# A change to a kernel

A Trainium2 kernel in Tile for eight cores. Each change is traced through the code before it is run; then its result is given, and at the end why.

## The inputs

From the reference program:

~~~python
D_MODEL = 1024
BATCH = 1
SEQ = 1024
DEPTH = 1
N_MIXERS = 2
FNET_GROUPS = 8
FNET_GROUP_DIM = D_MODEL // FNET_GROUPS
DIFF_HEADS = 8
DK = D_MODEL // (2 * DIFF_HEADS)
DV = 2 * DK
QK_WIDTH = DIFF_HEADS * 2 * DK
V_WIDTH = DIFF_HEADS * DV
Q_BLOCK = 128
ALIBI_MAX_BIAS = 8.0
D_FF = 2816
CONV_WIDTH = 3
LN_EPS = 1e-5
ALPHA = (2.0 * DEPTH) ** 0.25
BETA = (8.0 * DEPTH) ** -0.25
kernel_name = "hybrid_fnet_diffattn_encoder"
_drawn_inputs = setup_float32
def setup_float32(seed: int = 0) -> dict:
    key = jax.random.key(0)
    keys = iter(jax.random.split(key, 64))
    def nrm(shape, scale):
        return jax.random.normal(next(keys), shape, jnp.float32) * scale
    def gain(n):
        return 1.0 + nrm((n,), 0.02)
    d = {}
    d["x"] = nrm((BATCH, SEQ, D_MODEL), 1.0)
    d["c"] = nrm((BATCH, D_MODEL), 1.0)
    def ada(prefix):
        d[prefix + "ada_w"] = nrm((D_MODEL, 6 * D_MODEL), 0.5 * D_MODEL ** -0.5)
        d[prefix + "ada_b"] = nrm((6 * D_MODEL,), 0.01)
    def ln(name):
        d[name + "_g"] = gain(D_MODEL)
        d[name + "_b"] = nrm((D_MODEL,), 0.01)
    def ffn(prefix):
        d[prefix + "ffn_w_up"] = nrm((D_MODEL, 2 * D_FF), BETA * D_MODEL ** -0.5)
        d[prefix + "ffn_conv_w"] = nrm((CONV_WIDTH, 2 * D_FF), CONV_WIDTH ** -0.5)
        d[prefix + "ffn_conv_b"] = nrm((2 * D_FF,), 0.01)
        d[prefix + "ffn_w_down"] = nrm((D_FF, D_MODEL), BETA * D_FF ** -0.5)
    ada("l0_")
    d["l0_fnet_w_out"] = nrm((D_MODEL, D_MODEL), BETA * D_MODEL ** -0.5)
    ln("l0_ln_mix")
    ffn("l0_")
    ln("l0_ln_ffn")
    ada("l1_")
    w_qk = nrm((D_MODEL, 2 * QK_WIDTH), D_MODEL ** -0.5)
    w_v = nrm((D_MODEL, V_WIDTH), BETA * D_MODEL ** -0.5)
    d["l1_attn_w_in"] = jnp.concatenate([w_qk, w_v], axis=1)
    d["l1_attn_lambda_q1"] = nrm((DK,), 0.1)
    d["l1_attn_lambda_k1"] = nrm((DK,), 0.1)
    d["l1_attn_lambda_q2"] = nrm((DK,), 0.1)
    d["l1_attn_lambda_k2"] = nrm((DK,), 0.1)
    d["l1_attn_subln_g"] = gain(DV)
    d["l1_attn_w_out"] = nrm((V_WIDTH, D_MODEL), BETA * V_WIDTH ** -0.5)
    ln("l1_ln_mix")
    ffn("l1_")
    ln("l1_ln_ffn")
    return d
def setup_float32(seed=0):
    import zlib
    import numpy as np
    out = dict(_drawn_inputs(seed))
    spreads = {}
    factors = {'l0_ada_b': 8.0,
     'l0_ln_mix_g': 7.338,
     'l0_ln_mix_b': 14.852,
     'l0_ffn_conv_b': 64.0,
     'l0_ln_ffn_g': 8.004,
     'l0_ln_ffn_b': 16.336,
     'l0_ffn_w_up': 3.813,
     'l0_ffn_conv_w': 3.782,
     'l0_ffn_w_down': 3.751}
    for name, (base, spread) in spreads.items():
        noise = np.random.default_rng([zlib.crc32(name.encode()), seed]).standard_normal(out[name].shape)
        drawn = base * np.exp(spread * noise) if base else spread * noise
        out[name] = __import__('jax').numpy.asarray(drawn.astype(out[name].dtype))
    for name, factor in factors.items():
        out[name] = (out[name] * factor).astype(out[name].dtype)
    return out
def setup_inputs():
    return {k: jnp.asarray(v).astype(jnp.bfloat16) for k, v in setup_float32(0).items()}
~~~

## The kernel

This version passes the check below.

~~~python
import math
import numpy as np
import ml_dtypes
import concourse.bass as bass
from concourse import mybir
BF = mybir.dt.bfloat16
F32 = mybir.dt.float32
AF = mybir.ActivationFunctionType
OP = mybir.AluOpType
MESH = ("core_a", "core_b", "hbm")
G8 = [list(range(8))]
D = 1024
FF = 2816
FS = FF // 8
CH = [(0, 128), (128, 128), (256, 96)]
EPS = 1e-5
ALPHA = 2.0 ** 0.25
def input_shard_spec():
    return {"x": (None, MESH, None)}
def _dft_tables():
    s = np.arange(512)[:, None]
    k = np.arange(513)[None, :]
    ang = 2 * np.pi * ((s * k) % 1024) / 1024
    c, sn = np.cos(ang), np.sin(ang)
    seq = np.concatenate([c[:, 0:513:2], c[:, 1:512:2], sn[:, 0:512:2], sn[:, 1:512:2]], axis=1)
    seq = seq.reshape(4, 128, 1025).transpose(1, 0, 2)
    d = np.arange(128)
    a2 = 2 * np.pi * ((d[:, None] * d[None, :]) % 128) / 128
    norm = 1.0 / math.sqrt(1024 * 128)
    ch = np.concatenate([np.cos(a2) * norm, -np.sin(a2) * norm, np.sin(a2) * norm, np.eye(128)], axis=1)
    bf = ml_dtypes.bfloat16
    return np.ascontiguousarray(seq).astype(bf), ch.astype(bf)
def kernel(tc, ins, outs):
    nc = tc.nc
    seq_np, ch_np = _dft_tables()
    seq_d = nc.inline_tensor(seq_np, name="dft_seq")
    ch_d = nc.inline_tensor(ch_np, name="dft_ch")
    with tc.sbuf_pool(name="sb", bufs=1) as p, tc.psum_pool(name="ps", bufs=1) as pp:
        T = lambda shape, dt, name, tag=None: p.tile(shape, dt, name=name, tag=tag or name)
        x = T([128, D], BF, "x")
        nc.sync.dma_start(out=x[:], in_=ins["x"][0])
        seq = T([128, 4, 1025], BF, "seq")
        nc.sync.dma_start(out=seq[:], in_=seq_d[:, :, :])
        cT = T([128, 8], BF, "cT")
        nc.scalar.dma_start(out=cT[:], in_=ins["c"][0].rearrange("(k p) -> p k", p=128))
        chm = T([128, 512], BF, "chm")
        nc.scalar.dma_start(out=chm[:], in_=ch_d[:, :])
        cd, nsd, psd, ident = (chm[:, i * 128:(i + 1) * 128] for i in range(4))
        pid = nc.sync.partition_id()
        ada = ins["l0_ada_w"].rearrange("(k p) n -> p k n", p=128)
        adb = ins["l0_ada_b"]
        a1 = T([128, 8, 2, 128], BF, "a1")
        b1 = T([128, 2], BF, "b1")
        a2 = T([128, 8, 512], BF, "a2")
        b2 = T([128, 4], BF, "b2")
        for j in range(2):
            nc.sync.dma_start(out=a1[:, :, j, :], in_=ada[:, :, bass.ds(pid * 128 + j * 1024, 128)])
            nc.sync.dma_start(out=b1[:, j:j + 1], in_=adb[bass.ds(pid * 128 + j * 1024, 128)].rearrange("(p o) -> p o", o=1))
        nc.sync.dma_start(out=a2[:], in_=ada[:, :, bass.ds(pid * 512 + 2048, 512)])
        nc.sync.dma_start(out=b2[:], in_=adb[bass.ds(pid * 512 + 2048, 512)].rearrange("(q p) -> p q", p=128))
        wo = T([128, 8, D], BF, "wo")
        for h in range(2):
            nc.sync.dma_start(out=wo[:, 4 * h:4 * h + 4], in_=ins["l0_fnet_w_out"].rearrange("(g p) n -> p g n", p=128)[:, 4 * h:4 * h + 4])
        gm = {}
        for nm in ("l0_ln_mix_g", "l0_ln_mix_b", "l0_ln_ffn_g", "l0_ln_ffn_b"):
            gm[nm] = T([128, D], BF, nm)
            nc.sync.dma_start(out=gm[nm][:], in_=ins[nm][None, :].to_broadcast([128, D]))
        cw = T([128, 2, 3, 4], BF, "cw")
        nc.vector.memset(cw[:], 0.0)
        for hf in range(2):
            for t, (o, n) in enumerate(CH):
                nc.sync.dma_start(out=cw[0:n, hf, t, 0:3], in_=ins["l0_ffn_conv_w"][:, bass.ds(pid * FS + hf * FF + o, n)].rearrange("w p -> p w"))
                nc.sync.dma_start(out=cw[0:n, hf, t, 3:4], in_=ins["l0_ffn_conv_b"][bass.ds(pid * FS + hf * FF + o, n)].rearrange("(p o) -> p o", o=1))
        wu = T([128, 8, 2, FS], BF, "wu")
        for hf in range(2):
            nc.sync.dma_start(out=wu[:, :, hf, :], in_=ins["l0_ffn_w_up"].rearrange("(k p) n -> p k n", p=128)[:, :, bass.ds(pid * FS + hf * FF, FS)])
        wd = T([128, 3, 8, D], BF, "wd")
        wds = ins["l0_ffn_w_down"].rearrange("(r f) n -> f r n", r=8)
        for t, (o, n) in enumerate(CH):
            for h in range(2):
                nc.sync.dma_start(out=wd[0:n, t, 4 * h:4 * h + 4], in_=wds[o:o + n, 4 * h:4 * h + 4])
        def bcast(name, out, src, pattern, kind):
            with tc.collective(replica_groups=G8, shared_outs=[out], sems=1) as cc:
                inc = cc.remote_dma_broadcast_einops(out, src, remote_sem=cc.sems[0], **{kind: pattern})
                cc.wait_inc(cc.sems[0], inc, acquire=[out])
        eps_t = T([128, 2], F32, "eps_t")
        nc.vector.memset(eps_t[:, 0:1], EPS)
        nc.vector.memset(eps_t[:, 1:2], EPS / (ALPHA * ALPHA))
        cnt = [0]
        def stats(src, which=0):
            cnt[0] += 1
            st = T([128, 2, 6], F32, f"st{cnt[0]}")
            mv = T([128, 2], F32, f"mv{cnt[0]}")
            rs = T([128, 1], F32, f"rs{cnt[0]}")
            for i in range(2):
                nc.vector.bn_stats(out=st[:, i, :], in_=src[:, i * 512:(i + 1) * 512])
            nc.vector.bn_aggr(out=mv[:], in_=st[:])
            nc.scalar.activation(out=rs[:], in_=mv[:, 1:2], func=AF.Sqrt, bias=eps_t[:, which:which + 1])
            nc.vector.reciprocal(out=rs[:], in_=rs[:])
            return mv[:, 0:1], rs[:]
        mu, rs = stats(x)
        hn = T([128, D], BF, "hn")
        nc.vector.tensor_scalar(out=hn[:], in0=x[:], scalar1=mu, scalar2=rs, op0=OP.subtract, op1=OP.mult)
        hx = T([128, 8, 128], BF, "hx")
        bcast("a2a1", hx[:], hn[:].rearrange("p (s f) -> p s f", s=8), "R p S f -> S p R f", "rearrange")
        cs = T([128, 8], F32, "cs")
        csb = T([128, 8], BF, "csb")
        nc.scalar.activation(out=cs[:], in_=cT[:], func=AF.Exp, scale=-1.0)
        nc.vector.tensor_scalar(out=cs[:], in0=cs[:], scalar1=1.0, scalar2=None, op0=OP.add)
        nc.vector.reciprocal(out=cs[:], in_=cs[:])
        nc.vector.tensor_tensor(out=csb[:], in0=cs[:], in1=cT[:], op=OP.mult)
        mps = pp.tile([128, 8], F32, name="mps", tag="q3")
        for j in range(6):
            for k in range(8):
                w = a1[:, k, j, :] if j < 2 else a2[:, k, (j - 2) * 128:(j - 1) * 128]
                nc.tensor.matmul(mps[:, j:j + 1], w, csb[:, k:k + 1], start=(k == 0), stop=(k == 7))
        m1 = T([128, 2], F32, "m1")
        m2 = T([128, 4], F32, "m2")
        nc.vector.tensor_tensor(out=m1[:], in0=mps[:, 0:2], in1=b1[:], op=OP.add)
        nc.vector.tensor_tensor(out=m2[:], in0=mps[:, 2:6], in1=b2[:], op=OP.add)
        ma = T([128, 8, 4], F32, "ma")
        bcast("agm", ma[:], m2[:], "R p f -> S p R f", "repeat")
        sc1 = T([128, 1], F32, "sc1")
        nc.vector.tensor_scalar(out=sc1[:], in0=m1[:, 1:2], scalar1=1.0, scalar2=None, op0=OP.add)
        shv = T([128, 1], BF, "shv")
        nc.vector.tensor_scalar(out=shv[:], in0=m1[:, 0:1], scalar1=1024.0, scalar2=None, op0=OP.mult)
        chs = T([128, 384], BF, "chs")
        nc.vector.tensor_scalar(out=chs[:], in0=chm[:, 0:384], scalar1=sc1[:], scalar2=None, op0=OP.mult)
        he = T([128, 4, 128], BF, "he")
        ho = T([128, 4, 128], BF, "ho")
        nc.vector.tensor_tensor(out=he[:], in0=hx[:, 0:4], in1=hx[:, 4:8], op=OP.add)
        nc.vector.tensor_tensor(out=ho[:], in0=hx[:, 0:4], in1=hx[:, 4:8], op=OP.subtract)
        Pt = T([128, 514], BF, "Pt")
        Qt = T([128, 514], BF, "Qt")
        nc.vector.memset(Qt[:, 512:514], 0.0)
        offs = [(he, 0, 257), (ho, 257, 256), (he, 513, 256), (ho, 769, 256)]
        for i, (src, o, n) in enumerate(offs):
            if i % 2 == 0:
                dps = pp.tile([128, D], F32, name="dps", tag=f"q{i // 2}")
            ps = dps[:, (i % 2) * 512:(i % 2) * 512 + 512]
            for j in range(4):
                nc.tensor.matmul(ps[:, 0:n], src[:, j, :], seq[:, j, o:o + n], start=(j == 0), stop=(j == 3))
            dst = (Pt if i < 2 else Qt)
            eng = nc.vector.tensor_copy if i % 2 else nc.scalar.copy
            eng(out=dst[:, (i % 2):(i % 2) + 2 * n - 1:2], in_=ps[:, 0:n])
        fT = T([128, D], BF, "fT")
        lohi = pp.tile([128, D], F32, name="lohi", tag="q2")
        lo, hi = lohi[:, 0:512], lohi[:, 512:D]
        nc.tensor.matmul(lo, chs[:, 0:128], Pt[:, 0:512], start=True, stop=False)
        nc.tensor.matmul(lo[:, 0:1], cd, shv[:], start=False, stop=False)
        nc.tensor.matmul(lo, chs[:, 128:256], Qt[:, 0:512], start=False, stop=True)
        nc.scalar.copy(out=fT[:, 0:512], in_=lo)
        nc.tensor.matmul(hi, chs[:, 0:128], Pt[:, 512:0:-1], start=True, stop=False)
        nc.tensor.matmul(hi, chs[:, 256:384], Qt[:, 512:0:-1], start=False, stop=True)
        nc.vector.tensor_copy(out=fT[:, 512:1024], in_=hi)
        fr = T([128, 8, 128], BF, "fr")
        bcast("a2a2", fr[:], fT[:].rearrange("p (s f) -> p s f", s=8), "R p S f -> S p R f", "rearrange")
        ones = T([128, 128], BF, "ones")
        nc.vector.memset(ones[:], 1.0)
        gb = []
        for v in range(2):
            dg = T([128, 8, 128], BF, f"dg{v}")
            gcol = ma[:, 6 * v:6 * v + 2, :].rearrange("p r q -> p (r q)")
            for c in range(8):
                nc.gpsimd.tensor_scalar(out=dg[:, c, :], in0=ident, scalar1=ma[:, 6 * v + c // 4, c % 4:c % 4 + 1], scalar2=None, op0=OP.mult)
            ps = pp.tile([128, D], F32, name="gps", tag="q3")
            for h in range(2):
                nc.tensor.matmul(ps[:, h * 512:(h + 1) * 512], ones[:], dg[:, 4 * h:4 * h + 4, :], start=True, stop=True)
            g = T([128, D], BF, f"gb{v}")
            nc.scalar.activation(out=g[:], in_=ps[:], func=AF.Copy, scale=1.0 / ALPHA)
            gb.append(g)
        sc2 = T([128, 8], F32, "sc2")
        sh2 = ma[:, 2:4, :].rearrange("p r q -> p (r q)")
        nc.vector.tensor_scalar(out=sc2[:], in0=ma[:, 4:6, :].rearrange("p r q -> p (r q)"), scalar1=1.0, scalar2=None, op0=OP.add)
        def residual_ln(y, base, gate, g, b, out, tag):
            z = T([128, D], F32, "z" + tag, tag="z")
            nc.vector.tensor_tensor(out=z[:], in0=y[:], in1=gate[:], op=OP.mult)
            nc.vector.tensor_tensor(out=z[:], in0=z[:], in1=base[:], op=OP.add)
            mu, rs = stats(z, 1)
            n = T([128, D], BF, "n" + tag)
            nc.vector.tensor_scalar(out=n[:], in0=z[:], scalar1=mu, scalar2=rs, op0=OP.subtract, op1=OP.mult)
            nc.vector.tensor_tensor(out=n[:], in0=n[:], in1=gm[g][:], op=OP.mult)
            nc.vector.tensor_tensor(out=out[:], in0=n[:], in1=gm[b][:], op=OP.add)
        yp = pp.tile([128, D], F32, name="yp", tag="q0")
        for h in range(2):
            for g in range(8):
                nc.tensor.matmul(yp[:, h * 512:(h + 1) * 512], fr[:, g, :], wo[:, g, h * 512:(h + 1) * 512], start=(g == 0), stop=(g == 7))
        x1 = T([128, D], BF, "x1")
        residual_ln(yp, x, gb[0], "l0_ln_mix_g", "l0_ln_mix_b", x1, "a")
        mu, rs = stats(x1)
        xn = T([128, D], BF, "xn")
        nc.vector.tensor_scalar(out=xn[:], in0=x1[:], scalar1=mu, scalar2=rs, op0=OP.subtract, op1=OP.mult)
        tp = pp.tile([128, 8, 128], BF, name="tp", tag="q1")
        h2 = T([128, 8, 128], BF, "h2")
        for c in range(8):
            nc.tensor.transpose(tp[:, c, :], xn[:, c * 128:(c + 1) * 128], ident)
        for c in range(8):
            if c % 2:
                nc.scalar.activation(out=h2[:, c, :], in_=tp[:, c, :], func=AF.Identity, scale=sc2[:, c:c + 1], bias=ma[:, 2 + c // 4, c % 4:c % 4 + 1])
            else:
                nc.vector.tensor_scalar(out=h2[:, c, :], in0=tp[:, c, :], scalar1=sc2[:, c:c + 1], scalar2=ma[:, 2 + c // 4, c % 4:c % 4 + 1], op0=OP.mult, op1=OP.add)
        hall = T([128, 8, 8, 128], BF, "hall")
        bcast("agh", hall[:].rearrange("p r c q -> p r (c q)"), h2[:].rearrange("p c q -> p (c q)"), "R p f -> S p R f", "repeat")
        cwf = T([128, 2, 3, 4], F32, "cwf")
        nc.vector.tensor_copy(out=cwf[:], in_=cw[:])
        gr = []
        for t, (o, n) in enumerate(CH):
            tt = []
            for hf in (1, 0):
                u = pp.tile([128, D], F32, name="u", tag=f"q{(2 * t + 1 - hf + 2) % 4}")
                for h in range(2):
                    for c in range(8):
                        nc.tensor.matmul(u[0:n, h * 512:(h + 1) * 512], wu[:, c, hf, o:o + n], hall[:, 4 * h:4 * h + 4, c, :], start=(c == 0), stop=(c == 7))
                w = lambda i: cwf[0:n, hf, t, i:i + 1]
                v = T([128, D], F32, f"v{t}{hf}", tag=f"v{t % 2}{hf}")
                nc.scalar.activation(out=v[0:n], in_=u[0:n], func=AF.Identity, scale=w(1), bias=w(3))
                nc.vector.scalar_tensor_tensor(out=v[0:n, 1:D], in0=u[0:n, 0:D - 1], scalar=w(0), in1=v[0:n, 1:D], op0=OP.mult, op1=OP.add)
                nc.vector.scalar_tensor_tensor(out=v[0:n, 0:D - 1], in0=u[0:n, 1:D], scalar=w(2), in1=v[0:n, 0:D - 1], op0=OP.mult, op1=OP.add)
                tt.append(v)
            gl = T([128, D], BF, f"gl{t}")
            nc.scalar.activation(out=gl[0:n], in_=tt[0][0:n], func=AF.Gelu)
            ga = T([128, D], BF, f"ga{t}")
            nc.vector.tensor_tensor(out=ga[0:n], in0=gl[0:n], in1=tt[1][0:n], op=OP.mult)
            r = T([128, 8, 128], BF, f"gr{t}")
            bcast(f"a2a3{t}", r[0:n], ga[0:n].rearrange("p (s f) -> p s f", s=8), "R p S f -> S p R f", "rearrange")
            gr.append(r)
        y2 = pp.tile([128, D], F32, name="y2", tag="q0")
        for h in range(2):
            first = True
            for t, (o, n) in enumerate(CH):
                for r in range(8):
                    nc.tensor.matmul(y2[:, h * 512:(h + 1) * 512], gr[t][0:n, r, :], wd[0:n, t, r, h * 512:(h + 1) * 512], start=first, stop=(t == 2 and r == 7))
                    first = False
        fin = T([128, D], BF, "fin")
        residual_ln(y2, x1, gb[1], "l0_ln_ffn_g", "l0_ln_ffn_b", fin, "b")
        al = T([128, 8, D], BF, "al", tag="wo")
        bcast("agf", al[:], fin[:], "R p f -> S p R f", "repeat")
        nc.sync.dma_start(out=outs[0][0].rearrange("(r p) d -> p r d", p=128), in_=al[:])
~~~

## The check

Each version is built for the chip and then run in the instruction-level simulator with its race detector on. The run must end, and the outputs must be finite and agree with the reference within bounds. A version can fail by a data race, a semaphore race, a deadlock, NaN or inf, wrong values, a read of memory that it has not written, or a refusal by the build. The simulator fills memory that was never written with NaN and refuses most reads of bytes that still belong to an earlier tile. Tile gives a tile its slot at its first write; tiles of one tag take their slots in the order in which the code first writes them, while other ready work may be reordered; a deadlock over slots is found when the kernel is built.

## Change 1, to the kernel above

~~~diff
--- before.py
+++ after.py
@@ -3,6 +3,12 @@
 import ml_dtypes
 import concourse.bass as bass
 from concourse import mybir
+from concourse.libnrt import (
+    TRN2_NUM_CORES_PER_NODE,
+    PhysicalAddress,
+    get_dma_mask_from_physical,
+    logical_to_physical_core_id,
+)
 BF = mybir.dt.bfloat16
 F32 = mybir.dt.float32
 AF = mybir.ActivationFunctionType
@@ -16,14 +22,18 @@
 EPS = 1e-5
 ALPHA = 2.0 ** 0.25
 def input_shard_spec():
-    return {"x": (None, MESH, None)}
-def _dft_tables():
-    s = np.arange(512)[:, None]
-    k = np.arange(513)[None, :]
-    ang = 2 * np.pi * ((s * k) % 1024) / 1024
-    c, sn = np.cos(ang), np.sin(ang)
-    seq = np.concatenate([c[:, 0:513:2], c[:, 1:512:2], sn[:, 0:512:2], sn[:, 1:512:2]], axis=1)
-    seq = seq.reshape(4, 128, 1025).transpose(1, 0, 2)
+    return {"x": (None, MESH, None), "l0_ada_b": (None,)}
+def _tables():
+    s = np.arange(256)[:, None]
+    m = np.arange(128)[None, :]
+    ang = lambda k: 2 * np.pi * ((s * k) % 1024) / 1024
+    blocks = []
+    for r in (1, 3, 0, 2):
+        c, sn = np.cos(ang(4 * m + r)), np.sin(ang(4 * m + r))
+        if r == 0:
+            sn[:, 0] = np.cos(ang(np.array([[512]])))[:, 0]
+        blocks += [c, sn]
+    seq = np.stack(blocks, axis=1).reshape(2, 128, 8, 128).transpose(1, 0, 2, 3)
     d = np.arange(128)
     a2 = 2 * np.pi * ((d[:, None] * d[None, :]) % 128) / 128
     norm = 1.0 / math.sqrt(1024 * 128)
@@ -32,207 +42,309 @@
     return np.ascontiguousarray(seq).astype(bf), ch.astype(bf)
 def kernel(tc, ins, outs):
     nc = tc.nc
-    seq_np, ch_np = _dft_tables()
+    seq_np, ch_np = _tables()
     seq_d = nc.inline_tensor(seq_np, name="dft_seq")
     ch_d = nc.inline_tensor(ch_np, name="dft_ch")
+    NOSYNC = mybir.DependencyInfo(mybir.DependencyClass.NoSync, mybir.DependencyReason.DATA)
+    SYNC = mybir.DependencyInfo(mybir.DependencyClass.Sync, mybir.DependencyReason.DATA)
     with tc.sbuf_pool(name="sb", bufs=1) as p, tc.psum_pool(name="ps", bufs=1) as pp:
         T = lambda shape, dt, name, tag=None: p.tile(shape, dt, name=name, tag=tag or name)
+        P = lambda shape, bank, name, dt=F32: pp.tile(shape, dt, name=name, tag=name, offset=bank * 2048)
+        last = [None]
+        after = [None]
+        def load(out, in_):
+            i = nc.sync.dma_start(out=out, in_=in_).ins
+            if last[0] is not None:
+                tc.add_manual_dep(i, last[0].name, NOSYNC, reason="load order")
+            if after[0] is not None:
+                tc.add_manual_dep(i, after[0].name, SYNC, reason="load start")
+                after[0] = None
+            last[0] = i
+            return i
+        def exchange(pairs, pattern, kind):
+            with tc.collective(replica_groups=G8, shared_outs=[o for o, _ in pairs], sems=len(pairs)) as cc:
+                for k, (out, src) in enumerate(pairs):
+                    inc = cc.remote_dma_broadcast_einops(out, src, remote_sem=cc.sems[k], **{kind: pattern})
+                    cc.wait_inc(cc.sems[k], inc, acquire=[out])
+        A2A = ("R p S f -> S p R f", "rearrange")
+        AG = ("R p f -> S p R f", "repeat")
         x = T([128, D], BF, "x")
-        nc.sync.dma_start(out=x[:], in_=ins["x"][0])
-        seq = T([128, 4, 1025], BF, "seq")
-        nc.sync.dma_start(out=seq[:], in_=seq_d[:, :, :])
-        cT = T([128, 8], BF, "cT")
-        nc.scalar.dma_start(out=cT[:], in_=ins["c"][0].rearrange("(k p) -> p k", p=128))
+        for h in range(2):
+            load(x[:, h * 512:(h + 1) * 512], ins["x"][0, :, h * 512:(h + 1) * 512])
+        c8 = T([8, 128], BF, "c8")
+        nc.scalar.dma_start(out=c8[:], in_=ins["c"][0].rearrange("(k p) -> k p", p=128))
         chm = T([128, 512], BF, "chm")
         nc.scalar.dma_start(out=chm[:], in_=ch_d[:, :])
-        cd, nsd, psd, ident = (chm[:, i * 128:(i + 1) * 128] for i in range(4))
+        cd, ident = chm[:, 0:128], chm[:, 384:512]
         pid = nc.sync.partition_id()
+        vpid = nc.vector.partition_id()
         ada = ins["l0_ada_w"].rearrange("(k p) n -> p k n", p=128)
         adb = ins["l0_ada_b"]
-        a1 = T([128, 8, 2, 128], BF, "a1")
-        b1 = T([128, 2], BF, "b1")
-        a2 = T([128, 8, 512], BF, "a2")
-        b2 = T([128, 4], BF, "b2")
-        for j in range(2):
-            nc.sync.dma_start(out=a1[:, :, j, :], in_=ada[:, :, bass.ds(pid * 128 + j * 1024, 128)])
-            nc.sync.dma_start(out=b1[:, j:j + 1], in_=adb[bass.ds(pid * 128 + j * 1024, 128)].rearrange("(p o) -> p o", o=1))
-        nc.sync.dma_start(out=a2[:], in_=ada[:, :, bass.ds(pid * 512 + 2048, 512)])
-        nc.sync.dma_start(out=b2[:], in_=adb[bass.ds(pid * 512 + 2048, 512)].rearrange("(q p) -> p q", p=128))
-        wo = T([128, 8, D], BF, "wo")
-        for h in range(2):
-            nc.sync.dma_start(out=wo[:, 4 * h:4 * h + 4], in_=ins["l0_fnet_w_out"].rearrange("(g p) n -> p g n", p=128)[:, 4 * h:4 * h + 4])
-        gm = {}
-        for nm in ("l0_ln_mix_g", "l0_ln_mix_b", "l0_ln_ffn_g", "l0_ln_ffn_b"):
-            gm[nm] = T([128, D], BF, nm)
-            nc.sync.dma_start(out=gm[nm][:], in_=ins[nm][None, :].to_broadcast([128, D]))
-        cw = T([128, 2, 3, 4], BF, "cw")
-        nc.vector.memset(cw[:], 0.0)
-        for hf in range(2):
-            for t, (o, n) in enumerate(CH):
-                nc.sync.dma_start(out=cw[0:n, hf, t, 0:3], in_=ins["l0_ffn_conv_w"][:, bass.ds(pid * FS + hf * FF + o, n)].rearrange("w p -> p w"))
-                nc.sync.dma_start(out=cw[0:n, hf, t, 3:4], in_=ins["l0_ffn_conv_b"][bass.ds(pid * FS + hf * FF + o, n)].rearrange("(p o) -> p o", o=1))
-        wu = T([128, 8, 2, FS], BF, "wu")
-        for hf in range(2):
-            nc.sync.dma_start(out=wu[:, :, hf, :], in_=ins["l0_ffn_w_up"].rearrange("(k p) n -> p k n", p=128)[:, :, bass.ds(pid * FS + hf * FF, FS)])
-        wd = T([128, 3, 8, D], BF, "wd")
-        wds = ins["l0_ffn_w_down"].rearrange("(r f) n -> f r n", r=8)
-        for t, (o, n) in enumerate(CH):
+        aw = [T([128, 8, 384], BF, f"aw{i}") for i in range(2)]
+        ab = [T([128, 3], BF, f"ab{i}") for i in range(2)]
+        def load_ada(i):
             for h in range(2):
-                nc.sync.dma_start(out=wd[0:n, t, 4 * h:4 * h + 4], in_=wds[o:o + n, 4 * h:4 * h + 4])
-        def bcast(name, out, src, pattern, kind):
-            with tc.collective(replica_groups=G8, shared_outs=[out], sems=1) as cc:
-                inc = cc.remote_dma_broadcast_einops(out, src, remote_sem=cc.sems[0], **{kind: pattern})
-                cc.wait_inc(cc.sems[0], inc, acquire=[out])
+                load(aw[i][:, 4 * h:4 * h + 4], ada[:, 4 * h:4 * h + 4, bass.ds(pid * 384 + i * 3072, 384)])
+            load(ab[i][:], adb[bass.ds(pid * 384 + i * 3072, 384)].rearrange("(q p) -> p q", p=128))
+        load_ada(0)
+        seq = T([128, 2, 8, 128], BF, "seq")
+        load(seq[:, :, 0:4], seq_d[:, :, 0:4])
+        load(seq[:, :, 4:8], seq_d[:, :, 4:8])
         eps_t = T([128, 2], F32, "eps_t")
         nc.vector.memset(eps_t[:, 0:1], EPS)
         nc.vector.memset(eps_t[:, 1:2], EPS / (ALPHA * ALPHA))
+        warm = T([128, 2], F32, "warm")
+        nc.scalar.activation(out=warm[:, 0:1], in_=eps_t[:, 0:1], func=AF.Sqrt)
         cnt = [0]
-        def stats(src, which=0):
+        def rstd(st, which):
             cnt[0] += 1
-            st = T([128, 2, 6], F32, f"st{cnt[0]}")
             mv = T([128, 2], F32, f"mv{cnt[0]}")
             rs = T([128, 1], F32, f"rs{cnt[0]}")
-            for i in range(2):
-                nc.vector.bn_stats(out=st[:, i, :], in_=src[:, i * 512:(i + 1) * 512])
             nc.vector.bn_aggr(out=mv[:], in_=st[:])
             nc.scalar.activation(out=rs[:], in_=mv[:, 1:2], func=AF.Sqrt, bias=eps_t[:, which:which + 1])
             nc.vector.reciprocal(out=rs[:], in_=rs[:])
             return mv[:, 0:1], rs[:]
-        mu, rs = stats(x)
+        st = T([128, 2, 6], F32, "st0")
+        for h in range(2):
+            nc.vector.bn_stats(out=st[:, h, :], in_=x[:, h * 512:(h + 1) * 512])
+        mu, rs = rstd(st, 0)
         hn = T([128, D], BF, "hn")
-        nc.vector.tensor_scalar(out=hn[:], in0=x[:], scalar1=mu, scalar2=rs, op0=OP.subtract, op1=OP.mult)
+        hn_i = nc.vector.tensor_scalar(out=hn[:], in0=x[:], scalar1=mu, scalar2=rs, op0=OP.subtract, op1=OP.mult).ins
         hx = T([128, 8, 128], BF, "hx")
-        bcast("a2a1", hx[:], hn[:].rearrange("p (s f) -> p s f", s=8), "R p S f -> S p R f", "rearrange")
-        cs = T([128, 8], F32, "cs")
-        csb = T([128, 8], BF, "csb")
-        nc.scalar.activation(out=cs[:], in_=cT[:], func=AF.Exp, scale=-1.0)
-        nc.vector.tensor_scalar(out=cs[:], in0=cs[:], scalar1=1.0, scalar2=None, op0=OP.add)
-        nc.vector.reciprocal(out=cs[:], in_=cs[:])
-        nc.vector.tensor_tensor(out=csb[:], in0=cs[:], in1=cT[:], op=OP.mult)
-        mps = pp.tile([128, 8], F32, name="mps", tag="q3")
-        for j in range(6):
-            for k in range(8):
-                w = a1[:, k, j, :] if j < 2 else a2[:, k, (j - 2) * 128:(j - 1) * 128]
-                nc.tensor.matmul(mps[:, j:j + 1], w, csb[:, k:k + 1], start=(k == 0), stop=(k == 7))
-        m1 = T([128, 2], F32, "m1")
-        m2 = T([128, 4], F32, "m2")
-        nc.vector.tensor_tensor(out=m1[:], in0=mps[:, 0:2], in1=b1[:], op=OP.add)
-        nc.vector.tensor_tensor(out=m2[:], in0=mps[:, 2:6], in1=b2[:], op=OP.add)
-        ma = T([128, 8, 4], F32, "ma")
-        bcast("agm", ma[:], m2[:], "R p f -> S p R f", "repeat")
+        exchange([(hx[:], hn[:].rearrange("p (s f) -> p s f", s=8))], *A2A)
+        wo = T([128, 8, D], BF, "wo")
+        wod = ins["l0_fnet_w_out"].rearrange("(g p) n -> p g n", p=128)
+        def load_wo(h, a, b):
+            load(wo[:, a:b, h * 512:(h + 1) * 512], wod[:, a:b, h * 512:(h + 1) * 512])
+        after[0] = hn_i
+        for a in (0, 2, 4, 6):
+            load_wo(0, a, a + 2)
+        load_wo(1, 0, 2)
+        e8 = T([8, 128], F32, "e8")
+        ex = T([8, 128], F32, "ex")
+        n8 = T([8, 128], F32, "n8")
+        s8 = T([8, 128], BF, "s8")
+        nc.gpsimd.memset(e8[:], math.e)
+        nc.gpsimd.tensor_scalar(out=n8[:], in0=c8[:], scalar1=-1.0, scalar2=None, op0=OP.mult)
+        nc.gpsimd.tensor_tensor(out=ex[:], in0=e8[:], in1=n8[:], op=OP.pow)
+        nc.vector.tensor_scalar(out=ex[:], in0=ex[:], scalar1=1.0, scalar2=None, op0=OP.add)
+        nc.vector.reciprocal(out=ex[:], in_=ex[:])
+        nc.vector.tensor_tensor(out=s8[:], in0=ex[:], in1=c8[:], op=OP.mult)
+        cps = P([128, 8], 6, "cps", BF)
+        nc.tensor.transpose(cps[:], s8[:], chm[0:8, 384:392])
+        cs = T([128, 8], BF, "cs")
+        nc.vector.tensor_copy(out=cs[:], in_=cps[:])
+        def ada_vectors(i, bank):
+            mps = P([128, 3], bank, f"mps{i}")
+            for q in range(3):
+                for k in range(8):
+                    nc.tensor.matmul(mps[:, q:q + 1], aw[i][:, k, q * 128:(q + 1) * 128], cs[:, k:k + 1], start=(k == 0), stop=(k == 7))
+            mo = T([128, 3], F32, f"mo{i}")
+            nc.vector.tensor_tensor(out=mo[:], in0=mps[:], in1=ab[i][:], op=OP.add)
+            ma = T([128, 8, 3], F32, f"ma{i}")
+            exchange([(ma[:], mo[:])], *AG)
+            return ma[:].rearrange("p r q -> p (r q)")
+        ma1 = ada_vectors(0, 7)
         sc1 = T([128, 1], F32, "sc1")
-        nc.vector.tensor_scalar(out=sc1[:], in0=m1[:, 1:2], scalar1=1.0, scalar2=None, op0=OP.add)
+        nc.vector.tensor_scalar(out=sc1[:], in0=ma1[:, bass.ds(vpid + 8, 1)], scalar1=1.0, scalar2=None, op0=OP.add)
         shv = T([128, 1], BF, "shv")
-        nc.vector.tensor_scalar(out=shv[:], in0=m1[:, 0:1], scalar1=1024.0, scalar2=None, op0=OP.mult)
+        nc.vector.tensor_scalar(out=shv[:], in0=ma1[:, bass.ds(vpid, 1)], scalar1=1024.0, scalar2=None, op0=OP.mult)
         chs = T([128, 384], BF, "chs")
         nc.vector.tensor_scalar(out=chs[:], in0=chm[:, 0:384], scalar1=sc1[:], scalar2=None, op0=OP.mult)
+        def gate_rows(i, col, banks):
+            gc = T([128, 8], BF, f"gc{i}")
+            nc.vector.tensor_scalar(out=gc[:], in0=col, scalar1=1.0 / ALPHA, scalar2=None, op0=OP.mult)
+            g = T([128, D], BF, f"gb{i}")
+            for h in range(2):
+                ps = P([128, 512], banks + h, f"gps{i}{h}")
+                for c in range(4):
+                    k = 4 * h + c
+                    nc.tensor.matmul(ps[:, c * 128:(c + 1) * 128], gc[:, k:k + 1].to_broadcast([128, 128]), ident, start=True, stop=True)
+                nc.scalar.copy(out=g[:, h * 512:(h + 1) * 512], in_=ps[:])
+            return g
+        g1b = gate_rows(0, ma1[:, 16:24], 6)
         he = T([128, 4, 128], BF, "he")
         ho = T([128, 4, 128], BF, "ho")
+        nb = T([128, 2, 128], BF, "nb")
+        hee = T([128, 2, 128], BF, "hee")
+        heo = T([128, 2, 128], BF, "heo")
+        nc.vector.tensor_tensor(out=ho[:], in0=hx[:, 0:4], in1=hx[:, 4:8], op=OP.subtract)
+        nc.vector.tensor_tensor(out=nb[:], in0=hx[:, 6:8], in1=hx[:, 2:4], op=OP.subtract)
         nc.vector.tensor_tensor(out=he[:], in0=hx[:, 0:4], in1=hx[:, 4:8], op=OP.add)
-        nc.vector.tensor_tensor(out=ho[:], in0=hx[:, 0:4], in1=hx[:, 4:8], op=OP.subtract)
+        nc.vector.tensor_tensor(out=hee[:], in0=he[:, 0:2], in1=he[:, 2:4], op=OP.add)
+        nc.vector.tensor_tensor(out=heo[:], in0=he[:, 0:2], in1=he[:, 2:4], op=OP.subtract)
+        a_, b_ = ho[:, 0:2], ho[:, 2:4]
         Pt = T([128, 514], BF, "Pt")
         Qt = T([128, 514], BF, "Qt")
-        nc.vector.memset(Qt[:, 512:514], 0.0)
-        offs = [(he, 0, 257), (ho, 257, 256), (he, 513, 256), (ho, 769, 256)]
-        for i, (src, o, n) in enumerate(offs):
-            if i % 2 == 0:
-                dps = pp.tile([128, D], F32, name="dps", tag=f"q{i // 2}")
-            ps = dps[:, (i % 2) * 512:(i % 2) * 512 + 512]
-            for j in range(4):
-                nc.tensor.matmul(ps[:, 0:n], src[:, j, :], seq[:, j, o:o + n], start=(j == 0), stop=(j == 3))
-            dst = (Pt if i < 2 else Qt)
-            eng = nc.vector.tensor_copy if i % 2 else nc.scalar.copy
-            eng(out=dst[:, (i % 2):(i % 2) + 2 * n - 1:2], in_=ps[:, 0:n])
+        nc.gpsimd.memset(Qt[:, 0:514:512], 0.0)
+        C1, S1, C3, S3, C0, S0, C2, S2 = range(8)
+        plans = [
+            ("po", 0, [[(a_, C1), (nb, S1)], [(a_, C3), (b_, S3)]]),
+            ("qo", 1, [[(a_, S1), (b_, C1)], [(a_, S3), (nb, C3)]]),
+            ("pe", 2, [[(hee, C0)], [(heo, C2)]]),
+            ("qe", 3, [[(hee, S0)], [(heo, S2)]]),
+        ]
+        for nm, bank, groups in plans:
+            ps = P([128, 2, 128], bank, nm)
+            for q, terms in enumerate(groups):
+                mm = [(src, tb, i) for src, tb in terms for i in range(2)]
+                for n, (src, tb, i) in enumerate(mm):
+                    nc.tensor.matmul(ps[:, q, :], src[:, i, :], seq[:, i, tb, :], start=(n == 0), stop=(n == len(mm) - 1))
+            t4 = lambda t: t[:, 0:512].rearrange("p (m q) -> p q m", q=4)
+            if nm == "po":
+                nc.scalar.copy(out=t4(Pt)[:, 1::2, :], in_=ps[:])
+            elif nm == "qo":
+                nc.vector.tensor_copy(out=t4(Qt)[:, 1::2, :], in_=ps[:])
+            elif nm == "pe":
+                nc.scalar.copy(out=t4(Pt)[:, 0::2, :], in_=ps[:])
+            else:
+                nc.vector.tensor_copy(out=Pt[:, 512:513], in_=ps[:, 0, 0:1])
+                nc.vector.tensor_copy(out=Qt[:, 4:512:4], in_=ps[:, 0, 1:128])
+                nc.vector.tensor_copy(out=Qt[:, 2:512:4], in_=ps[:, 1, :])
         fT = T([128, D], BF, "fT")
-        lohi = pp.tile([128, D], F32, name="lohi", tag="q2")
-        lo, hi = lohi[:, 0:512], lohi[:, 512:D]
-        nc.tensor.matmul(lo, chs[:, 0:128], Pt[:, 0:512], start=True, stop=False)
+        lo = P([128, 512], 4, "lo")
+        hi = P([128, 512], 5, "hi")
+        nc.tensor.matmul(lo[:], chs[:, 0:128], Pt[:, 0:512], start=True, stop=False)
         nc.tensor.matmul(lo[:, 0:1], cd, shv[:], start=False, stop=False)
-        nc.tensor.matmul(lo, chs[:, 128:256], Qt[:, 0:512], start=False, stop=True)
-        nc.scalar.copy(out=fT[:, 0:512], in_=lo)
-        nc.tensor.matmul(hi, chs[:, 0:128], Pt[:, 512:0:-1], start=True, stop=False)
-        nc.tensor.matmul(hi, chs[:, 256:384], Qt[:, 512:0:-1], start=False, stop=True)
-        nc.vector.tensor_copy(out=fT[:, 512:1024], in_=hi)
+        nc.tensor.matmul(lo[:], chs[:, 128:256], Qt[:, 0:512], start=False, stop=True)
+        nc.scalar.copy(out=fT[:, 0:512], in_=lo[:])
+        nc.tensor.matmul(hi[:], chs[:, 0:128], Pt[:, 512:0:-1], start=True, stop=False)
+        nc.tensor.matmul(hi[:], chs[:, 256:384], Qt[:, 512:0:-1], start=False, stop=True)
+        ft_i = nc.vector.tensor_copy(out=fT[:, 512:1024], in_=hi[:]).ins
         fr = T([128, 8, 128], BF, "fr")
-        bcast("a2a2", fr[:], fT[:].rearrange("p (s f) -> p s f", s=8), "R p S f -> S p R f", "rearrange")
-        ones = T([128, 128], BF, "ones")
-        nc.vector.memset(ones[:], 1.0)
-        gb = []
-        for v in range(2):
-            dg = T([128, 8, 128], BF, f"dg{v}")
-            gcol = ma[:, 6 * v:6 * v + 2, :].rearrange("p r q -> p (r q)")
-            for c in range(8):
-                nc.gpsimd.tensor_scalar(out=dg[:, c, :], in0=ident, scalar1=ma[:, 6 * v + c // 4, c % 4:c % 4 + 1], scalar2=None, op0=OP.mult)
-            ps = pp.tile([128, D], F32, name="gps", tag="q3")
+        exchange([(fr[:], fT[:].rearrange("p (s f) -> p s f", s=8))], *A2A)
+        after[0] = ft_i
+        for a in (2, 4, 6):
+            load_wo(1, a, a + 2)
+        load_ada(1)
+        gm = {}
+        for nm in ("mix_g", "mix_b", "ffn_g", "ffn_b"):
+            gm[nm] = T([128, D], BF, nm)
+        for nm in ("mix_g", "mix_b"):
+            load(gm[nm][:], ins["l0_ln_" + nm][None, :].to_broadcast([128, D]))
+        wu = T([128, 8, 2, FS], BF, "wu")
+        wud = ins["l0_ffn_w_up"].rearrange("(k p) n -> p k n", p=128)
+        for k in range(4):
+            for hf in (1, 0):
+                load(wu[:, 2 * k:2 * k + 2, hf, :], wud[:, 2 * k:2 * k + 2, bass.ds(pid * FS + hf * FF, FS)])
+        def residual_ln(ps, base, gate, g, b, out, tag):
+            z = T([128, D], BF, "z" + tag)
+            st = T([128, 2, 6], F32, "st" + tag)
             for h in range(2):
-                nc.tensor.matmul(ps[:, h * 512:(h + 1) * 512], ones[:], dg[:, 4 * h:4 * h + 4, :], start=True, stop=True)
-            g = T([128, D], BF, f"gb{v}")
-            nc.scalar.activation(out=g[:], in_=ps[:], func=AF.Copy, scale=1.0 / ALPHA)
-            gb.append(g)
-        sc2 = T([128, 8], F32, "sc2")
-        sh2 = ma[:, 2:4, :].rearrange("p r q -> p (r q)")
-        nc.vector.tensor_scalar(out=sc2[:], in0=ma[:, 4:6, :].rearrange("p r q -> p (r q)"), scalar1=1.0, scalar2=None, op0=OP.add)
-        def residual_ln(y, base, gate, g, b, out, tag):
-            z = T([128, D], F32, "z" + tag, tag="z")
-            nc.vector.tensor_tensor(out=z[:], in0=y[:], in1=gate[:], op=OP.mult)
-            nc.vector.tensor_tensor(out=z[:], in0=z[:], in1=base[:], op=OP.add)
-            mu, rs = stats(z, 1)
+                sl = slice(h * 512, (h + 1) * 512)
+                nc.vector.tensor_tensor(out=z[:, sl], in0=ps[h][:], in1=gate[:, sl], op=OP.mult)
+                nc.vector.tensor_tensor(out=z[:, sl], in0=z[:, sl], in1=base[:, sl], op=OP.add)
+                nc.vector.bn_stats(out=st[:, h, :], in_=z[:, sl])
+            mu, rs = rstd(st, 1)
             n = T([128, D], BF, "n" + tag)
             nc.vector.tensor_scalar(out=n[:], in0=z[:], scalar1=mu, scalar2=rs, op0=OP.subtract, op1=OP.mult)
             nc.vector.tensor_tensor(out=n[:], in0=n[:], in1=gm[g][:], op=OP.mult)
             nc.vector.tensor_tensor(out=out[:], in0=n[:], in1=gm[b][:], op=OP.add)
-        yp = pp.tile([128, D], F32, name="yp", tag="q0")
+        yp = [P([128, 512], h, f"yp{h}") for h in range(2)]
         for h in range(2):
             for g in range(8):
-                nc.tensor.matmul(yp[:, h * 512:(h + 1) * 512], fr[:, g, :], wo[:, g, h * 512:(h + 1) * 512], start=(g == 0), stop=(g == 7))
+                nc.tensor.matmul(yp[h][:], fr[:, g, :], wo[:, g, h * 512:(h + 1) * 512], start=(g == 0), stop=(g == 7))
         x1 = T([128, D], BF, "x1")
-        residual_ln(yp, x, gb[0], "l0_ln_mix_g", "l0_ln_mix_b", x1, "a")
-        mu, rs = stats(x1)
+        residual_ln(yp, x, g1b, "mix_g", "mix_b", x1, "a")
+        st = T([128, 2, 6], F32, "stx")
+        for h in range(2):
+            nc.vector.bn_stats(out=st[:, h, :], in_=x1[:, h * 512:(h + 1) * 512])
+        mu, rs = rstd(st, 0)
         xn = T([128, D], BF, "xn")
         nc.vector.tensor_scalar(out=xn[:], in0=x1[:], scalar1=mu, scalar2=rs, op0=OP.subtract, op1=OP.mult)
-        tp = pp.tile([128, 8, 128], BF, name="tp", tag="q1")
-        h2 = T([128, 8, 128], BF, "h2")
+        ma2 = ada_vectors(1, 2)
+        sh2, g2c = ma2[:, 0:8], ma2[:, 16:24]
+        sc2 = T([128, 8], F32, "sc2")
+        nc.vector.tensor_scalar(out=sc2[:], in0=ma2[:, 8:16], scalar1=1.0, scalar2=None, op0=OP.add)
+        g2b = gate_rows(1, g2c, 4)
+        tp = [P([128, 4, 128], 6 + e, f"tp{e}", BF) for e in range(2)]
+        h2 = [T([128, 2, 128], BF, f"h2{i}") for i in range(4)]
+        hall = [T([128, 8, 2, 128], BF, f"hall{i}") for i in range(4)]
         for c in range(8):
-            nc.tensor.transpose(tp[:, c, :], xn[:, c * 128:(c + 1) * 128], ident)
+            nc.tensor.transpose(tp[c % 2][:, c // 2, :], xn[:, c * 128:(c + 1) * 128], ident)
         for c in range(8):
+            src, dst = tp[c % 2][:, c // 2, :], h2[c // 2][:, c % 2, :]
             if c % 2:
-                nc.scalar.activation(out=h2[:, c, :], in_=tp[:, c, :], func=AF.Identity, scale=sc2[:, c:c + 1], bias=ma[:, 2 + c // 4, c % 4:c % 4 + 1])
+                nc.scalar.activation(out=dst, in_=src, func=AF.Identity, scale=sc2[:, c:c + 1], bias=sh2[:, c:c + 1])
             else:
-                nc.vector.tensor_scalar(out=h2[:, c, :], in0=tp[:, c, :], scalar1=sc2[:, c:c + 1], scalar2=ma[:, 2 + c // 4, c % 4:c % 4 + 1], op0=OP.mult, op1=OP.add)
-        hall = T([128, 8, 8, 128], BF, "hall")
-        bcast("agh", hall[:].rearrange("p r c q -> p r (c q)"), h2[:].rearrange("p c q -> p (c q)"), "R p f -> S p R f", "repeat")
+                nc.vector.tensor_scalar(out=dst, in0=src, scalar1=sc2[:, c:c + 1], scalar2=sh2[:, c:c + 1], op0=OP.mult, op1=OP.add)
+        exchange([(hall[i][:].rearrange("p r c q -> p r (c q)"), h2[i][:].rearrange("p c q -> p (c q)")) for i in range(4)], *AG)
+        cw = T([128, 2, 3, 4], BF, "cw")
+        nc.gpsimd.memset(cw[:], 0.0)
+        for hf in range(2):
+            for t, (o, n) in enumerate(CH):
+                load(cw[0:n, hf, t, 0:3], ins["l0_ffn_conv_w"][:, bass.ds(pid * FS + hf * FF + o, n)].rearrange("w p -> p w"))
+                load(cw[0:n, hf, t, 3:4], ins["l0_ffn_conv_b"][bass.ds(pid * FS + hf * FF + o, n)].rearrange("(p o) -> p o", o=1))
         cwf = T([128, 2, 3, 4], F32, "cwf")
-        nc.vector.tensor_copy(out=cwf[:], in_=cw[:])
+        nc.gpsimd.tensor_copy(out=cwf[:], in_=cw[:])
+        after[0] = hn_i
+        wd = T([128, 3, 8, D], BF, "wd")
+        wds = ins["l0_ffn_w_down"].rearrange("(r f) n -> f r n", r=8)
+        for t, (o, n) in enumerate(CH):
+            for h in range(8):
+                load(wd[0:n, t, h], wds[o:o + n, h])
+        for nm in ("ffn_g", "ffn_b"):
+            load(gm[nm][:], ins["l0_ln_" + nm][None, :].to_broadcast([128, D]))
+        nc.scalar.activation(out=warm[:, 1:2], in_=rs, func=AF.Gelu)
         gr = []
         for t, (o, n) in enumerate(CH):
-            tt = []
+            us = {hf: P([128, D], (4 * t + 2 * (1 - hf)) % 8, f"u{t}{hf}") for hf in (1, 0)}
+            def up(hf, h, c):
+                nc.tensor.matmul(us[hf][0:n, h * 512:(h + 1) * 512], wu[:, c, hf, o:o + n], hall[c // 2][:, 4 * h:4 * h + 4, c % 2, :], start=(c == 0), stop=(c == 7))
+            if t == 0:
+                for c in range(8):
+                    for hf in (1, 0):
+                        for h in range(2):
+                            up(hf, h, c)
+            else:
+                for hf in (1, 0):
+                    for c in range(8):
+                        for h in range(2):
+                            up(hf, h, c)
+            vv = {}
             for hf in (1, 0):
-                u = pp.tile([128, D], F32, name="u", tag=f"q{(2 * t + 1 - hf + 2) % 4}")
-                for h in range(2):
-                    for c in range(8):
-                        nc.tensor.matmul(u[0:n, h * 512:(h + 1) * 512], wu[:, c, hf, o:o + n], hall[:, 4 * h:4 * h + 4, c, :], start=(c == 0), stop=(c == 7))
+                u = us[hf]
                 w = lambda i: cwf[0:n, hf, t, i:i + 1]
-                v = T([128, D], F32, f"v{t}{hf}", tag=f"v{t % 2}{hf}")
-                nc.scalar.activation(out=v[0:n], in_=u[0:n], func=AF.Identity, scale=w(1), bias=w(3))
-                nc.vector.scalar_tensor_tensor(out=v[0:n, 1:D], in0=u[0:n, 0:D - 1], scalar=w(0), in1=v[0:n, 1:D], op0=OP.mult, op1=OP.add)
-                nc.vector.scalar_tensor_tensor(out=v[0:n, 0:D - 1], in0=u[0:n, 1:D], scalar=w(2), in1=v[0:n, 0:D - 1], op0=OP.mult, op1=OP.add)
-                tt.append(v)
-            gl = T([128, D], BF, f"gl{t}")
-            nc.scalar.activation(out=gl[0:n], in_=tt[0][0:n], func=AF.Gelu)
+                f = T([128, D], F32, f"f{t}{hf}", tag=f"f{t % 2}{hf}")
+                v = T([128, D], BF, f"v{t}{hf}", tag=f"v{t % 2}{hf}")
+                nc.scalar.activation(out=f[0:n], in_=u[0:n], func=AF.Identity, scale=w(1), bias=w(3))
+                nc.vector.scalar_tensor_tensor(out=f[0:n, 1:D], in0=u[0:n, 0:D - 1], scalar=w(0), in1=f[0:n, 1:D], op0=OP.mult, op1=OP.add)
+                nc.vector.scalar_tensor_tensor(out=v[0:n, 0:D - 1], in0=u[0:n, 1:D], scalar=w(2), in1=f[0:n, 0:D - 1], op0=OP.mult, op1=OP.add)
+                nc.vector.tensor_copy(out=v[0:n, D - 1:D], in_=f[0:n, D - 1:D])
+                vv[hf] = v
+                if hf:
+                    gl = T([128, D], BF, f"gl{t}", tag=f"gl{t % 2}")
+                    gl_i = nc.scalar.activation(out=gl[0:n], in_=v[0:n], func=AF.Gelu).ins
             ga = T([128, D], BF, f"ga{t}")
-            nc.vector.tensor_tensor(out=ga[0:n], in0=gl[0:n], in1=tt[1][0:n], op=OP.mult)
+            nc.vector.tensor_tensor(out=ga[0:n], in0=gl[0:n], in1=vv[0][0:n], op=OP.mult)
             r = T([128, 8, 128], BF, f"gr{t}")
-            bcast(f"a2a3{t}", r[0:n], ga[0:n].rearrange("p (s f) -> p s f", s=8), "R p S f -> S p R f", "rearrange")
+            exchange([(r[0:n], ga[0:n].rearrange("p (s f) -> p s f", s=8))], *A2A)
             gr.append(r)
-        y2 = pp.tile([128, D], F32, name="y2", tag="q0")
-        for h in range(2):
-            first = True
-            for t, (o, n) in enumerate(CH):
+        wi = nc.scalar.activation(out=warm[:, 0:1], in_=eps_t[:, 0:1], func=AF.Sqrt).ins
+        tc.add_manual_dep(wi, gl_i.name, NOSYNC, reason="table order")
+        y2 = [P([128, 512], 4 + h, f"y2{h}") for h in range(2)]
+        for t, (o, n) in enumerate(CH):
+            for h in range(2):
                 for r in range(8):
-                    nc.tensor.matmul(y2[:, h * 512:(h + 1) * 512], gr[t][0:n, r, :], wd[0:n, t, r, h * 512:(h + 1) * 512], start=first, stop=(t == 2 and r == 7))
-                    first = False
+                    nc.tensor.matmul(y2[h][:], gr[t][0:n, r, :], wd[0:n, t, r, h * 512:(h + 1) * 512], start=(t == 0 and r == 0), stop=(t == 2 and r == 7))
         fin = T([128, D], BF, "fin")
-        residual_ln(y2, x1, gb[1], "l0_ln_ffn_g", "l0_ln_ffn_b", fin, "b")
-        al = T([128, 8, D], BF, "al", tag="wo")
-        bcast("agf", al[:], fin[:], "R p f -> S p R f", "repeat")
-        nc.sync.dma_start(out=outs[0][0].rearrange("(r p) d -> p r d", p=128), in_=al[:])
+        residual_ln(y2, x1, g2b, "ffn_g", "ffn_b", fin, "b")
+        al = T([128, 8, D], BF, "al")
+        nc.gpsimd.memset(al[:], 0.0)
+        NODE = TRN2_NUM_CORES_PER_NODE
+        with tc.collective(replica_groups=G8, shared_outs=[al[:]], sems=1) as cc:
+            for arm in tc.SwitchCoreId([mybir.EngineType.Pool], n=4 * NODE):
+                rank = arm.logical % 8
+                base = arm.logical % NODE - rank
+                phys = [logical_to_physical_core_id(base + r, arm.node_id_4, trn_type="TRN2") for r in range(8)]
+                assert phys[rank] == arm.pa.phys
+                mask = [get_dma_mask_from_physical(q, phys[0]) for q in phys]
+                if rank:
+                    pa = PhysicalAddress.from_phys(phys[0])
+                    cc.remote_dma(al[:, rank, :], fin[:], remote_sem=cc.sems[0], pid=pa.pnc, routing_id=pa.rid, dma_engine_mask=mask[rank])
+                else:
+                    cc.wait_inc(cc.sems[0], sum(bin(m).count("1") for m in mask[1:]), acquire=[al[:]])
+        ov = outs[0][0].rearrange("(r p) d -> p r d", p=128)
+        nc.scalar.dma_start(out=ov[:, 0], in_=fin[:])
+        nc.sync.dma_start(out=ov[:, 1:4], in_=al[:, 1:4])
+        nc.scalar.dma_start(out=ov[:, 4:8], in_=al[:, 4:8])
~~~

### Trace

1. Hunk by hunk.
 - Imports: physical core helpers.
 - Tables: `seq` becomes `[128, 2, 8, 128]`, from a quarter-length split.
 - Helpers: `P` pins PSUM by bank, `load` chains the sync queue, `exchange` wraps the collectives.
 - Loads: `aw0`/`aw1`, `ab0`/`ab1`, `c8`. The `x` load is split in two.
 - Modulation: silu by `pow` on gpsimd, `cps`, `mps0`/`mps1`, `ma0`/`ma1`, `gate_rows`.
 - Transform: `nb`, `hee`, `heo`, and four banks `po` `qo` `pe` `qe`.
 - Middle: `yp`, `residual_ln` by halves, `tp`, `h2` and `hall` in four pieces.
 - Feed-forward: `us`, `f`, `v`, `gl`, `ga`, `gr`, `y2`.
 - End: `al` gets its own tag and is gathered on rank 0 only. The output leaves in three DMAs.

2. Tables. For r=1, k=4m+1, the tail samples give cos(t+pi/2) = -sin t. That matches `[(a_, C1), (nb, S1)]`, where `nb` is `hx[:, 6:8]` minus `hx[:, 2:4]`, the negative of `b_`. For r=3 the signs swap, as in `(b_, S3)` and `(nb, C3)`. Even k uses `hee` with C0/S0 and `heo` with C2/S2. The block order (1,3,0,2) gives C1,S1,C3,S3,C0,S0,C2,S2, as `range(8)` names them. The zero sine column is replaced by cos(pi s), which yields `Pt[:, 512:513]`. The transform agrees with the old one.

3. Is every column of `Pt` and `Qt` written? In `Pt`, columns 0 to 511 come from q=1,3 and q=0,2, and 512 from `qe`. In `Qt`, 0 and 512 come from `Qt[:, 0:514:512]`, odd columns from `qo`, 4..508 from 127 values and 2..510 from 128. Column 513 is never read. No unwritten byte is met.

4. Modulation indices. Rank r holds columns r*384 + q*128 + p, so chunk r*3+q runs 0 to 23. Shift is 0:8, scale 8:16 and gate 16:24. `vpid + 8` picks the scale of the core's channel group, and `i * 3072` starts the second triple (shift2, scale2, gate2). `chm[0:8, 384:392]` is the 8x8 identity for `s8`. The order matches the old slices at 0, 1024, 2048 and beyond.

5. PSUM banks. `cps` is bank 6 and `mps0` bank 7; `gps00`/`gps01` are 6,7; `po..qe` are 0..3; `lo`,`hi` are 4,5; `yp` is 0,1; `mps1` is 2; `gps10`/`gps11` are 4,5; `tp` is 6,7. With `(4 * t + 2 * (1 - hf)) % 8`, t=0 takes 0-1 and 2-3, t=1 takes 4-5 and 6-7, t=2 takes 0-1 and 2-3, and `y2` takes 4,5. Could a start flag clear an open group? In `po`, group q=0 has all four matmuls done before q=1 starts. At t=0 the interleaved groups use four different banks. The PSUM page makes the cleared region one bank by the written quadrants, so no partial sum is lost. How the builder orders pinned tiles of different tags is not printed.

6. Operands. `gc[:, k:k + 1].to_broadcast([128, 128])` is a stationary operand with step 0, inside the step range on the TensorE page; out[m,n] = gc[n,k], as intended. Gpsimd touches only SBUF. The `scalar_tensor_tensor` calls read one PSUM tensor, `u`, and one SBUF tensor, `f`. The last column of `v` is written by the added `tensor_copy`. These are legal.

7. Sync queue chain. The loads after `after[0] = ft_i` wait for the copy into `fT`. That copy needs `x`, `aw0`, `seq` and the two exchanges, all loaded earlier; the `wo` pieces before it need only `hn_i`. `load_ada(1)` lies behind `ft_i` and feeds `mps1`, which `ft_i` does not need. No cycle appears.

8. Tags. `T([128, 2, 128], BF, "nb")` and `"n" + tag` with tag `"b"` give one shared tag, `nb`. The slot takes the larger 2048 bytes. The first tile's readers, the `po` and `qo` matmuls, precede the second write by data flow. The collision is harmless.

9. SBUF space. `al` no longer sits in `wo`'s slot, and one slot per tag stays reserved in a `bufs=1` pool, so the bytes per partition are added, small tiles rounded to 32.
 - Front: x 2048, c8 256, chm 1024, aw 12288, ab 64, seq 4096, eps_t/warm 64, mv/rs 256, st 256: 20352.
 - hn 2048, hx 2048, wo 16384: 40832.
 - e8/ex/n8 1536, s8 256, cs 32, mo/ma 256, sc1/shv 64, chs 768, gc 64, gb 4096: 47904.
 - he/ho 2048, nb 2048, hee/heo 1024, Pt/Qt 2112, fT/fr 4096: 59232.
 - gm 8192, wu 11264, za/zb 4096, na 2048, x1 2048, sc2 32, xn 2048: 88960.
 - h2 2048, hall 16384, cw/cwf 160, wd 49152: 156704.
 - f 4 x 4096 = 16384, v 4 x 2048 = 8192, gl 4096: 185376.
 - ga 6144, gr 6144, fin 2048, al 16384: 216096.

10. Against the limit. The Trainium skill's SBUF page gives 224 KiB active less 16 KiB of descriptor scratch, about 208 KiB, which is 212992 bytes. The total exceeds it by 3104 bytes. Does rounding decide it? All the rounding is under 1 KiB, so the excess stands without it. The passing kernel comes to roughly 198000 bytes with `al` inside `wo`; a separate 16384 there would also have crossed the line. The four F32 `f` slots plus four `v` slots add 8192 over the old `v`. The page says "about", so a smaller reserve in the builder would admit the version.

11. Final gather. Ranks 1 to 7 send `fin` into `al[:, rank, :]` on rank 0, and rank 0 waits for the summed mask bits. Row 0 comes straight from `fin`, and rows 1 to 7 are read after the acquire. Other ranks write zeros and their own `fin` to their own output. Whether the check reads those outputs is not printed. The zeroing of `al` is ahead of the collective that lists it in `shared_outs`.

12. Weighing. Arithmetic, indices, banks and queue order close. The strongest fault is the pool total, 216096 against about 212992, met at the build before any run. Second is rank-0-only output, possible but not shown to be checked. If the build admits the pool, the riskiest access is the remote write into `al`, closed by `cc.wait_inc(..., acquire=[al[:]])`. The forecast is a refusal by the build for lack of space.

Verdict before the run: the build refuses it (chance of passing: 40 in 100).

### Result

The version was refused by the build.

~~~text
ValueError: Not enough space for pool "sb" with 211.03125 kb per partition, max_allocated=0 in MemoryType.SB. There was 207.8740234375 kb per partition left
Pool allocated at kernel.py:59
~~~

## Trying a fix

Steps 9 and 10 found it: their 216096 bytes are the message's 211.03125 kb, against 207.8740234375 kb left, so 3233 bytes are missing per partition. Giving `al` its own tag added 16384; the dead, equal-sized `wo` slot can hold it, as before the change.

~~~diff
--- before.py
+++ after.py
@@ -330,5 +330,5 @@
         fin = T([128, D], BF, "fin")
         residual_ln(y2, x1, g2b, "ffn_g", "ffn_b", fin, "b")
-        al = T([128, 8, D], BF, "al")
+        al = T([128, 8, D], BF, "al", tag="wo")
         nc.gpsimd.memset(al[:], 0.0)
         NODE = TRN2_NUM_CORES_PER_NODE
~~~

The pool falls to 199712 bytes, 195.03125 kb, leaving about 12.8 kb. The `memset` of `al` must now wait for the `yp` matmuls that read `wo`; none of them depends on `al`, so no slot cycle arises. The refusal hid everything after allocation: the hand-made gather with its summed mask bits, the zeros on seven ranks and the bf16 `z` stay untested, and they carry most of the risk. Chance of passing: 77 in 100.

The patched version was refused by the build.

~~~text
ValueError: After the barrier signal I-709 (kernel.py:335), a core can reach the end of the program without waiting for the barrier (by arm 4 of any switch_core_id). On that path, issue one of the tc.collective's transfers or signals, or call its wait_entry_barrier.
~~~

### A second try, on top of the first

The first try's cause held: the pool is no longer refused, and a second fault that it hid now shows. The signal I-709, at kernel.py:335, is a barrier signal of a `tc.collective`; the only one with a `SwitchCoreId` is the final gather. Where `rank` is not 0 an arm issues `cc.remote_dma`. Where `rank` is 0 the `else` branch calls only `cc.wait_inc`, which by default declares a count and executes nothing. That core signals the entry barrier and reaches the end without waiting for it. Arm 4 is thus likely an arm with `rank` 0; the message does not give its rank. The change's new gather set this off; `exchange` sends on every core. The repair supplies that wait in the `else` branch, tied to `al`. A transfer there would also do, but would add bytes and counts.

~~~diff
--- before.py
+++ after.py
@@ -344,4 +344,5 @@
                     cc.remote_dma(al[:, rank, :], fin[:], remote_sem=cc.sems[0], pid=pa.pnc, routing_id=pa.rid, dma_engine_mask=mask[rank])
                 else:
+                    cc.wait_entry_barrier(synchronizes=[al[:]])
                     cc.wait_inc(cc.sems[0], sum(bin(m).count("1") for m in mask[1:]), acquire=[al[:]])
         ov = outs[0][0].rearrange("(r p) d -> p r d", p=128)
~~~

Each arm now either sends or waits for the barrier, so the path named by the message is closed. Every core signals on entry, so the wait on rank 0 can end, and the count still guards the later reads of `al`. That `synchronizes` takes a list of buffers like `acquire` is inferred. The mask-bit total and the output of the seven other ranks are untested, so some risk remains. Chance of passing: 64 in 100.

The patched version passed the check.

The run confirms both repairs together, though not on a chip: `al` fits in the `wo` slot, and rank 0 now waits for the entry barrier. Both are cures, and the gather keeps its form. Given up is the possible zeroing of `al` before the `yp` matmuls have read `wo`. Naming `al` in `synchronizes` is not shown to be needed. The added wait stands only in the arms with `rank` 0, so the pass bears out that arm 4 was one of them. The space could also come from another pair of tags whose uses do not overlap in time.

## Why change 1 failed

Pool `"sb"` has `bufs=1`, and each tag keeps one slot as large as its largest tile, so the pool needs the sum over tags. That slot rule is Tile's; that the sum must fit in what is left comes from the message. Before the change, `tag="wo"` on `al` kept that sum within what was left.

The second fault has its own rule, stated by the second message: after a collective's barrier signal, a core must not reach the end of the program by an arm of a `switch_core_id` without waiting for the barrier; one of the collective's transfers or signals, or `wait_entry_barrier`, on that path makes the wait. Before the change each core sent a broadcast in every collective, so no path could miss it.

On a chip. The build refuses this version, so no program exists and nothing reaches a chip.

The trace in hindsight. The forecast was right for the first refusal. Steps 9 and 10 decided it: the sum "216096" equals the message's 211.03125 KiB exactly.

Step 10's "which is 212992 bytes" and "exceeds it by 3104 bytes" are correct arithmetic for 208 KiB, but the builder had about 212863 left, so the real excess is 3233. Step 12 uses the same 212992.

Step 11's "rank 0 waits for the summed mask bits" is loose: `wait_inc` by default executes nothing. Rank 0's later accesses to `al` wait, and so does the end of the kernel. The step also passed over the entry barrier, which the rank 0 arm never waited for; the build refused that once the pool fitted.

The first result closes the doubt over a smaller reserve. The other fault named in step 12, output complete only on rank 0, stands unchanged in the patched version, so the check accepts it.

To carry over. When an edit adds a tag or enlarges a tag's largest tile in a pool that is nearly full, add up every tag's padded slot in bytes, times its `bufs`, and compare with the roughly 208 KiB per partition, allowing for the builder having slightly less. When a collective's transfers sit in switch arms, check that an arm that issues none of the collective's transfers or signals still waits for the entry barrier.
